# A change to a kernel

A Trainium2 kernel in Tile. Each change is traced through the code before it is run; then its result is given, and at the end why.

## The inputs

From the reference program:

~~~python
D_MODEL = 1024
BATCH = 1
SEQ = 256
DEPTH = 1
EPS = 1e-6
MLA_HEADS = 8
MLA_NOPE = 64
MLA_ROPE = 32
MLA_V = 64
MLA_QK = MLA_NOPE + MLA_ROPE
MLA_Q_LORA = 384
MLA_KV_LORA = 256
ROPE_THETA = 10000.0
Q_BLOCK = 128
GDN_HEADS = 8
GDN_DK = 64
GDN_DV = 64
CONV_WIDTH = 4
CHUNK = 64
MLA_OUT = MLA_HEADS * MLA_V
GDN_OUT = GDN_HEADS * GDN_DV
D_MIX = MLA_OUT + GDN_OUT
IN_SIZES = (MLA_Q_LORA, MLA_KV_LORA, MLA_ROPE,
            GDN_HEADS * GDN_DK, GDN_HEADS * GDN_DK, GDN_HEADS * GDN_DV,
            GDN_HEADS * GDN_DV, GDN_HEADS, GDN_HEADS)
IN_DIM = sum(IN_SIZES)
CONV_CH = 2 * GDN_HEADS * GDN_DK + GDN_HEADS * GDN_DV
N_EXPERTS = 32
TOP_K = 4
D_EXPERT = D_MODEL
SWIGLU_ALPHA = 1.702
SWIGLU_LIMIT = 7.0
EXPERT_BLOCK = 256
kernel_name = 'hybrid_mla_gdn_moe_adaln_block'
~~~

The reference program's inputs, by name, type and shape:

~~~text
x: float32 [1, 256, 1024]
c: float32 [1, 1024]
positions: int32 [1, 256]
ada_w: float32 [1, 1024, 6144]
ada_b: float32 [1, 6144]
norm1_g: float32 [1, 1024]
w_in: float32 [1, 1024, 2736]
q_norm_g: float32 [1, 384]
w_q_b: float32 [1, 384, 768]
kv_norm_g: float32 [1, 256]
w_kv_b: float32 [1, 256, 1024]
mla_out_g: float32 [1, 512]
conv_w: float32 [1, 4, 1536]
A_log: float32 [1, 8]
dt_bias: float32 [1, 8]
gdn_norm_g: float32 [1, 64]
w_out: float32 [1, 1024, 1024]
norm2_g: float32 [1, 1024]
router_w: float32 [1, 1024, 32]
router_b: float32 [1, 32]
w_gate_up: float32 [1, 32, 1024, 2048]
b_gate_up: float32 [1, 32, 2048]
w_down: float32 [1, 32, 1024, 1024]
b_down: float32 [1, 32, 1024]
final_g: float32 [1024]
~~~

## The kernel

This version passes the check below. Parts that the changes do not touch are left out, as marked.

~~~python
import numpy as np
from contextlib import ExitStack
import concourse.bass as bass
import concourse.tile as tile
from concourse import mybir
from concourse._compat import with_exitstack
F32 = mybir.dt.float32
F32R = mybir.dt.float32r
I32 = mybir.dt.int32
BF16 = mybir.dt.bfloat16
AF = mybir.ActivationFunctionType
OP = mybir.AluOpType
# ... lines 13 to 15 left out
T = 256
EPS = 1e-6
NE = 32
CAP = 64
BIG = 3.0e38
_COLS = {}
_n = 0
# ... lines 23 to 30 left out
def constants():
# ... lines 32 to 65 left out
    base = np.array([sum(w for r, _, w in ITEMS if r == q) for q in range(NE)], np.float32)
# ... lines 67 to 104 left out
class Arena:
    def __init__(self, t, places):
        self.t, self.places, self.holes = t, list(places), []
    def add(self, t, cols):
        self.holes.append((t, 0, cols))
    def alloc(self, n, low=False):
        if self.places:
            return Buf(self.t, self.places.pop(0), n)
# ... lines 113 to 116 left out
        at = lo if low else hi - n
        self.holes.remove((t, lo, hi))
        for h in ((t, lo, at), (t, at + n, hi)):
            if h[2] > h[1]:
                self.holes.append(h)
        return Buf(t, at, n)
    def free(self, *bufs):
        for b in bufs if not self.places else ():
            t, lo, hi = b.t, b.at, b.at + b.n
            for h in list(self.holes):
                if h[0] is t and h[2] == lo:
                    lo = h[1]
                    self.holes.remove(h)
                elif h[0] is t and h[1] == hi:
                    hi = h[2]
                    self.holes.remove(h)
            self.holes.append((t, lo, hi))
    def take(self, b):
        t, lo, hi = next(h for h in self.holes if h[0] is b.t and h[1] <= b.at and b.at + b.n <= h[2])
        self.holes.remove((t, lo, hi))
        self.holes += [h for h in ((t, lo, b.at), (t, b.at + b.n, hi)) if h[2] > h[1]]
    def room(self, n):
        return sum((h[2] - h[1]) // n for h in self.holes)
class Buf:
    def __init__(self, t, at, n):
        self.t, self.at, self.n = t, at, n
        self.ap = t[:, at:at + n]
    def __getitem__(self, k):
        return self.ap[k]
    def r(self, *a, **k):
        return self.ap.rearrange(*a, **k)
class Rot:
    def __init__(self, mem, n, bufs):
        self.b = [mem.alloc(n) for _ in range(bufs)]
        self.mem, self.i = mem, 0
    def __call__(self):
        self.i += 1
        return self.b[self.i % len(self.b)].ap
    def free(self):
        self.mem.free(*self.b)
ARENA = 34816
PLACES = [3072, 7680, 20480, 15360, 9552, 25088, 6656, 21760, 10240, 0, 26112, 28160, 17056, 31744, 22528, 23040, 32768, 4608, 19456, 5120, 13824, 11264, 512, 25088, 7680, 2560, 16384, 18432, 29440, 20480, 2048, 27136, 7168, 4608, 3584, 14336, 8192, 22528, 26112, 27136, 11264, 3584, 6656, 19456, 5632, 2048, 25088, 26624, 32256, 28160, 512, 10240, 7680, 1024, 11264, 3072, 27136, 4608, 10240, 18432, 4608, 18432, 30720, 9216, 8192, 20480, 21504, 6656, 29696, 27136, 2048, 28160, 7680, 31744, 3072, 29184, 3584, 2048, 25088, 22784, 26368, 22528, 26112, 23040, 23552, 24576, 24064]
NSLOT = 6
NSMALL = 4062
STATIC = 2
GWAYS = [(0, "P"), (1, "A"), (2, "P"), (3, "A")]
LAND = [11, 13, 12, 19, 0, 6, 9, 10, 7, 14, 15, 18, 8, 17, 16, 5, 3, 1, 2, 4]
ITEMS = [(r, 0, CAP) for r in range(STATIC)]
_kinds = {"D": [(r, h, CAP >> h) for r in range(2, 6) for h in range(2)], "A": [(r, 0, CAP) for r in range(6, 18)],
          "B": [(r, 0, CAP // 2) for r in range(18, NE)]}
# ... lines 167 to 181 stand in the diff
    nc = tc.nc
    cst = ctx.enter_context(tc.tile_pool(name="cst", bufs=1))
    slots = ctx.enter_context(tc.tile_pool(name="slots", bufs=1))
    ps = ctx.enter_context(tc.tile_pool(name="ps", bufs=1, space=PSUM)).tile([128, 4096], F32, name="ps")
    mem = Arena(cst.tile([128, ARENA], F32, name="arena"), PLACES)
    al, fr = mem.alloc, mem.free
    def bank(i, n=1):
        return ps[:, 512 * i:512 * (i + n)]
    with tc.high_priority(offset=-15):
        class Banks:
            def __init__(self, *ids):
                self.ids, self.i = ids, 0
            def __call__(self, name=None):
                self.i += 1
                return bank(self.ids[(self.i - 1) % len(self.ids)])
        smalls = cst.tile([128, NSMALL], F32, name="smalls")
        used = [0]
    def sm(name, n):
        at = used[0]
        used[0] += n
        assert used[0] <= NSMALL
        return smalls[:, at:at + n]
    def c3(name, *shape):
        ap = sm(name, int(np.prod(shape)))
        if len(shape) == 1:
            return ap
        if len(shape) == 2:
            return ap.rearrange("p (a b) -> p a b", a=shape[0])
        return ap.rearrange("p (a b c) -> p a b c", a=shape[0], b=shape[1])
    def bcast_row(ap, n):
        return bass.AP(tensor=ap.tensor, offset=ap.offset, ap=[[0, 128], [1, n]])
    def bc(ap, *shape):
        return ap.to_broadcast([ap.shape[0]] + list(shape))
    with tc.high_priority(offset=-247):
        V, S, PE, G = nc.vector, nc.scalar, nc.tensor, nc.gpsimd
        eps_t = sm("eps_t", 1)
# ... lines 218 to 224 left out
    def rstd(dst, src, scale):
        XA(dst, src, AF.Ln, bias=eps_t, scale=scale)
        XA(dst, dst, AF.Exp, scale=-0.5)
# ... lines 228 to 231 left out
    def mm3(o, a, b, start, stop):
        PE.matmul(o, a[0], b[0], start=start, stop=False, skip_group_check=True)
        PE.matmul(o, a[0], b[1], start=False, stop=False, skip_group_check=True)
        PE.matmul(o, a[1], b[0], start=False, stop=stop, skip_group_check=True)
    def split(hi, lo, src, eng=None):
        last_hi[0] = S.activation(hi, src, AF.Copy)
        (eng or V).tensor_tensor(lo, src, f32(hi), op=OP.subtract)
    cT = sm("cT", 8)
    nc.sync.dma_start(cT, A["c"])
    posi = cst.tile([128, T], I32, name="posi")
    nc.scalar.dma_start(posi, bcast_row(A["positions"], T))
    K = cst.tile([128, NCONST], F32, name="K")
    nc.scalar.dma_start(K[:, 0:129], A["consts"][:, 0:129])
    early = sm("early", 1137)
    vec, vc, dg = early[:, 0:128], early[:, 128:241], early[:, 241:497]
    pmSs = [early[:, 497:625], early[:, 625:753]]
    rw = early[:, 753:1009].rearrange("p (k e) -> p k e", k=8)
    gg, egs = early[:, 1009:1073], early[:, 1073:1137].rearrange("p (a t h) -> p a t h", a=4, t=2)
    nc.scalar.dma_start(vec, A["vec"])
    xb = al(2048)
    xt = xb.r("p (t d) -> p t d", t=2)
# ... lines 253 to 255 left out
    def load_head(g):
        k0, n = GR[g]
        c = slice(k0 * 128, (k0 + n) * 128)
        b = []
        for a in range(2):
            w = al(1024 * n, low=True)
# ... lines 262 to 264 left out
            b.append(w)
        for lo, hi in ((0, 1024), (1024, 1712)):
            w = al((hi - lo) * n, low=True)
            nc.sync.dma_start(w.r("p (k n) -> p k n", k=n), A["w_in"][c, lo:hi].rearrange("(k p) n -> p k n", p=128))
            b.append(w)
# ... lines 270 to 272 left out
    gates = sm("gates", 16)
    nc.sync.dma_start(gates, bcast_row(A["gates"], 16))
    nc.sync.dma_start(gg, bcast_row(A["gdn_norm_g"], 64))
    def kc(name):
        lo, hi = _COLS[name]
        return K[:, lo:hi]
    with tc.high_priority(offset=-35):
        ident = kc("ident")
        lt, leb, bones, tri = kc("lt"), kc("leb"), kc("bones"), kc("tri")
        cmask, le64, iota = kc("cmask"), kc("le64"), kc("iota")
        ones = sm("ones", 128)
# ... lines 284 to 292 left out
        XA(dst, src, AF.Exp, scale=-1.0)
        XA(dst, dst, AF.Ln, bias=1.0)
        XA(dst, dst, AF.Exp, scale=-1.0)
# ... lines 296 to 303 left out
        with tc.manual_schedule(engines={mybir.EngineType.Activation}):
# ... lines 305 to 315 left out
        V.tensor_scalar(kk, ang, 0.15915494309189535, MAGIC, op0=OP.mult, op1=OP.add)
        V.tensor_scalar(kk, kk, MAGIC, None, op0=OP.subtract)
# ... lines 318 to 357 left out
    def modulate_head(g):
        k0, n = GR[g]
        bufs = heads_[g]
# ... lines 361 to 377 left out
    def project_head(g):
        k0, n = GR[g]
        bufs = heads_[g]
# ... lines 381 to 411 left out
    with tc.high_priority(offset=-120):
# ... lines 413 to 417 left out
        bgu = sm("bgu", 512)
# ... lines 419 to 434 left out
        S.activation(ac, src, AF.Identity, scale=cwc[:, 3, m:m + 1])
        for s in (1, 2, 3):
            V.scalar_tensor_tensor(ac[:, s:256], src[:, 0:256 - s], cwc[:, 3 - s, m:m + 1], ac[:, s:256], op0=OP.mult, op1=OP.add)
    with tc.high_priority(offset=430):
        QNb = al(2048)
        QN = QNb.r("p (m s t) -> p m s t", m=4, s=2)
        G4 = Banks(0, 1, 2)
    for m in range(4):
# ... lines 443 to 446 left out
        sg = QN[:, m].rearrange("p s t -> p (s t)")
        if m < 2:
            last = S.activation(sg, ac, AF.Silu)
# ... lines 450 to 473 left out
        for dst, lo, sc in ((kk2, 0, -1.0), (kinv, 0, 0.5), (rq, 16, -0.5)):
            XA(dst.rearrange("p t h -> p (t h)"), ln2[:, lo:lo + 16], AF.Exp, scale=sc)
    with tc.high_priority(offset=120):
        V.tensor_scalar(rq, rq, 0.125, None, op0=OP.mult)
        t2.free()
        t2 = Rot(mem, 512, 2)
    with tc.high_priority(offset=4):
# ... lines 481 to 485 left out
        V.tensor_tensor(e2, e2, e1, op=OP.min)
# ... lines 487 to 489 left out
        XA(beta, bv, AF.Exp, scale=-1.0)
        V.tensor_scalar(beta, beta, 1.0, None, op0=OP.add)
        V.reciprocal(beta, beta)
        XA(e2, e2, AF.Ln, bias=1.0)
        V.scalar_tensor_tensor(e2, e1, 0.0, e2, op0=OP.max, op1=OP.add)
# ... lines 495 to 499 left out
        V.tensor_tensor(bhf, bhf, kk2, op=OP.mult)
        gha = gh.rearrange("p t q m -> p (t q m)")
        pg = lb()
# ... lines 503 to 524 left out
    def over(ap):
# ... lines 526 to 562 left out
    VC = VCb.r("p (m t) -> p m t", m=4)
# ... lines 564 to 571 left out
    with tc.high_priority(offset=-10):
        gslot = [slots.tile([128, 2048], F32, name=f"gs{i}", tag=f"slot{i}") for i in range(NSLOT - 2, NSLOT)]
        cols = c3("cols", 3, 8)
        gt1c, sh2c, G2c = cols[:, 0], cols[:, 1], cols[:, 2]
# ... lines 576 to 590 left out
                    (V if way == "V" else G).scalar_tensor_tensor(acc, b, cs[:, k:k + 1], acc, op0=OP.mult, op1=OP.add)
                else:
                    (V if way == "V" else G).tensor_scalar(acc, b, cs[:, k:k + 1], None, op0=OP.mult)
# ... lines 594 to 655 left out
        V.tensor_tensor(X0b.r(g16, g=16), MDb.r(g16, g=16), kc("neg16")[:, None, :].to_broadcast([128, 16, 32]), op=OP.mult)
        G.tensor_tensor(off.r(g16, g=16), MDb.r(g16, g=16), kc("lev16")[:, None, :].to_broadcast([128, 16, 32]), op=OP.mult)
# ... lines 658 to 662 left out
    with tc.high_priority(offset=247):
        for i in range(1, 16):
            pr = X1b[:, 0:i * i].rearrange("p (c j) -> p c j", c=i)
# ... lines 666 to 689 left out
    for t in range(2):
        cl = slice(256 * t, 256 * t + 256)
        p = Gh[t]()
        for h in range(8):
            for c in range(2):
                lo, up = slice(64 * c, 64 * c + 32), slice(64 * c + 32, 64 * c + 64)
                ch = slice(256 * t + 32 * h, 256 * t + 32 * h + 32)
                PE.matmul(p[up, 32 * h:32 * h + 32], MT[t][lo, h * 64 + 32:h * 64 + 64], TNb[lo, ch], start=True, stop=True,
                          tile_position=(64 * c, 64 * c + 32))
        for c in range(2):
            up = slice(64 * c + 32, 64 * c + 64)
            S.activation(PPb[up, cl], p[up, 0:256], AF.Copy)
        p = Gh[t]()
        for h in range(8):
            for c in range(2):
                lo, up = slice(64 * c, 64 * c + 32), slice(64 * c + 32, 64 * c + 64)
                ch = slice(256 * t + 32 * h, 256 * t + 32 * h + 32)
                PE.matmul(p[lo, 32 * h:32 * h + 32], PPb[up, ch], TTb[up, ch], start=True, stop=True,
                          tile_position=(64 * c + 32, 64 * c))
# ... lines 709 to 715 left out
    with tc.issue_after(inv16.ins):
        for m in range(0, 4, 2):
            ac, sg = VC[:, m:m + 2].rearrange("p m t -> p (m t)"), tv()
# ... lines 719 to 750 left out
    with tc.issue_after(inv16.ins):
        for t in range(2):
            sg = tv()
# ... lines 754 to 757 left out
    with tc.high_priority(offset=-183):
# ... lines 759 to 762 left out
        V.scalar_tensor_tensor(G2c, G2c, 1.0, n2c, op0=OP.add, op1=OP.mult)
        rw2 = c3("rw2", 8, NE)
# ... lines 765 to 774 left out
    with tc.high_priority(offset=-235):
        ob, og, kS = XXb, [X0b.ap, X1b.ap], off
# ... lines 777 to 802 left out
        V.tensor_tensor(h8(vn[t][r]), h8(pu[r]), along(bhf[r, t]), op=OP.mult)
# ... lines 804 to 884 left out
    with tc.high_priority(offset=120):
        for t in range(2):
            L = 128 * (t + 1)
            for m in range(4):
# ... lines 889 to 906 left out
                pt = ptr()[:, 0:2 * L]
# ... lines 908 to 928 left out
    with tc.high_priority(offset=-183):
        for t in range(2):
# ... lines 931 to 942 left out
            p = bank(t)
            for m in range(4):
                PE.transpose(p[:, m * 128:(m + 1) * 128], on2[:, m * 128:(m + 1) * 128], ident)
            pm4 = p.rearrange("p (m t) -> p m t", m=4)
            split(cH[:, 4:8, t * 128:(t + 1) * 128], cL[:, 4:8, t * 128:(t + 1) * 128], pm4)
    pmx = [bank(0), bank(1), bank(2), bank(3)]
# ... lines 949 to 954 left out
    def addend(k, dc, start, stop):
        c = slice(dc * 128, dc * 128 + 128)
        mm3(mix(dc), (wsp[k][0][:, c], wsp[k][1][:, c]), (cH[:, k], cL[:, k]), start, stop)
    for n, k in enumerate((4, 5, 6, 7, 0, 1, 2, 3)):
        w = FS[2 + n % 3]
        split(w[:, 0:1024], w[:, 1024:2048], wob[k].ap, G if n < 4 else V)
# ... lines 961 to 963 left out
    fr(*wob.values())
    x2T = xT
    pl, pq2 = bank(4), bank(5)
    for dc in range(8):
# ... lines 968 to 973 left out
        js = slice(32 * j, 32 * j + 32)
        PE.matmul(pl[js, 0:256], rw2[:, dc], x2T[:, dc], start=dc < 4, stop=dc > 3, tile_position=(0, 32 * j))
        PE.matmul(pq2[js, 0:256], ones[:, 0:32], sq, start=dc < 4, stop=dc > 3, tile_position=(0, 32 * j))
    with tc.high_priority(offset=180):
        plS, pqS = t2()[:, 0:256], t2()[:, 0:256]
        S.activation(plS, pl[:, 0:256], AF.Copy)
        V.tensor_copy(pqS, pq2[:, 0:256])
        p = bank(6)
    with tc.high_priority(offset=-260):
        for t in range(2):
            PE.matmul(p[:, 64 + t:65 + t], pqS[:, t * 128:(t + 1) * 128], kc("rep4")[:, 0:1], start=True, stop=True)
            routed = PE.matmul(p[:, t * NE:(t + 1) * NE], plS[:, t * 128:(t + 1) * 128], kc("rep4"), start=True, stop=True)
    r2 = sm("r2", 2)
    rstd(r2, p[:, 64:66], 1.0 / D)
    lg, l2, M, W = c3("lg", 2, NE), c3("l2", 2, NE), c3("M", 2, NE), c3("W", 2, NE)
# ... lines 989 to 991 left out
    with tc.high_priority(offset=117):
        bd, gt2 = early[:, 0:1024], K[:, 129:641]
        nc.sync.dma_start(bd[NE:2 * NE], A["b_down"])
    with tc.high_priority(offset=-138):
        for b in range(2):
            p, c = bank(7), slice(b * 512, (b + 1) * 512)
            PE.matmul(p, ones, gacc[:, c], start=True, stop=True)
            S.activation(gt2[b * 64:b * 64 + 64], p[b * 64:b * 64 + 64], AF.Copy)
            V.tensor_tensor(bd[NE:2 * NE, c], bd[NE:2 * NE, c], p[NE:2 * NE], op=OP.mult)
    with tc.high_priority(offset=-240):
        fr(*accs)
# ... lines 1003 to 1007 left out
        fr(XXb, zb, qhb, khb, vtb, oTb)
    with tc.high_priority(offset=-25):
        trib, onesb = K[:, 963:1027].bitcast(BF16), early[:, 1024:1088].bitcast(BF16)
        Mb = early[:, 1088:1120].bitcast(BF16).rearrange("p (t e) -> p t e", t=2)
        G.tensor_copy(trib, tri)
        G.tensor_copy(onesb, ones)
        v8, nm, den = c3("v8", 2, 8), sm("nm", 2), sm("den", 2)
# ... lines 1015 to 1020 left out
    def spin(n, after, o=bank(2)):
        for _ in range(n):
            with tc.issue_after(after.ins):
                after = PE.matmul(o, ident, bgu, start=True, stop=True)
    spin(2, routed)
    V.tensor_tensor(Mb, l2, lg, op=OP.not_equal)
    pb = Banks(4, 5, 6, 7)
    pp, pq = pb("ppos"), bank(3)
# ... lines 1029 to 1031 left out
    V.tensor_tensor(M, l2, lg, op=OP.not_equal)
    pw = c3("posw", 2, 2, NE)
    V.scalar_tensor_tensor(pw[:, :, 0], pp[:, 0:2 * NE].rearrange("p (t e) -> p t e", t=2), 1.0, M, op0=OP.add, op1=OP.mult)
    px = Banks(0, 1)
    xb = al(2048)
    xt = xb.r("p (t d) -> p t d", t=2)
    for t in range(2):
        for q in range(2):
            p = px()
            for d in range(4):
# ... lines 1042 to 1050 stand in the diff
            return slice(r, r + 1)
        if r not in regs:
            regs[r] = nc.sync.value_load(idx[0:1, r:r + 1], min_val=0, max_val=NE - 1)
        return bass.ds(regs[r], 1)
    def pump(static=False):
        free = []
        while len(free) < len(chunks) and mem.room(2048) > 0 and not (static and chunks[len(free)][1] >= STATIC):
            free.append(al(2048, low=True))
        for b in [free[i] for i in LAND] if static else free:
            kind, r, k = chunks.pop(0)
            if kind == "gu":
                nc.sync.dma_start(b.ap, A["w_gate_up"][expert(r), k * 128:(k + 1) * 128, :].rearrange("a p n -> (a p) n"))
            elif r == ITEMS[-1][0]:
                na = 4 if k == 3 else 8
                for a in range(0, 8, na):
                    for h in range(2):
                        nc.sync.dma_start(b.r("p (a h n) -> p a h n", a=8, h=2)[:, a:a + na, h],
                                          A["w_down"][expert(r), a * 128:(a + na) * 128, h * 512 + k * 128:h * 512 + (k + 1) * 128].rearrange("e (a p) n -> p (e a) n", p=128))
            else:
# ... lines 1070 to 1088 stand in the diff
            at = (posB if half else pos)[:, t, r:r + 1] if r >= STATIC else pw[:, t, 0, r:r + 1]
            to, num = o[:, t], (iota if r >= STATIC else kc("iota1"))[:, 0:w]
            if twice and w < CAP:
                to, num = to.rearrange("p (c s) -> p c s", c=2), num[:, None, :].to_broadcast([128, 2, w])
            eng.tensor_scalar(to, num, at, sc[:, t], op0=OP.is_equal, op1=OP.mult)
    r2t = r2.rearrange("p (t a) -> p t a", t=2)
    def cols_of(n):
# ... lines 1096 to 1199 stand in the diff
        V.tensor_copy(bfrom, po[:, 64:64 + NE])
        V.tensor_copy(bto, po[:, 128:128 + NE])
        kb, ob, slot1 = c3("kb", 2, NE), c3("ob", 2, NE), c3("slot1", 2, NE)
        V.tensor_tensor(slot1, pos, kc("base")[:, None, :].to_broadcast([128, 2, NE]), op=OP.subtract)
        V.tensor_scalar(mr, slot1, 0.0, None, op0=OP.is_ge)
        V.tensor_scalar(kb, slot1, 64.0, None, op0=OP.is_ge)
        for k in (128.0, 192.0):
            V.scalar_tensor_tensor(kb, slot1, k, kb, op0=OP.is_ge, op1=OP.add)
        V.scalar_tensor_tensor(slot1, kb, -64.0, slot1, op0=OP.mult, op1=OP.add)
        V.tensor_scalar(slot1, slot1, 1.0, None, op0=OP.add)
        V.tensor_tensor(ob, kb, bfrom[:, None, :].to_broadcast([128, 2, NE]), op=OP.add)
        V.tensor_scalar(ob, ob, 1.0, None, op0=OP.add)
        V.tensor_tensor(ob, ob, mr, op=OP.mult)
        V.tensor_scalar(ob, ob, 1.0, None, op0=OP.subtract)
        brank, boh, bexp = sm("brank", 1), sm("boh", NE), sm("bexp", 1)
        e = slice(0, NE)
        V.tensor_scalar(boh[e], bto[e], kc("ecol")[e], 0.0, op0=OP.is_le, op1=OP.add, accum_out=brank[e])
        V.tensor_scalar(boh[e], iota[e, 0:NE], brank[e], None, op0=OP.is_equal)
# ... lines 1218 to 1239 stand in the diff
    def weights():
        V.tensor_scalar(nm, v8[:, :, 0], -1.0, None, op0=OP.mult)
        for t in range(2):
            S.activation(W[:, t], lg[:, t], AF.Exp, bias=nm[:, t:t + 1])
            V.scalar_tensor_tensor(W[:, t], W[:, t], 1.0, M[:, t], op0=OP.mult, op1=OP.mult, accum_out=den[:, t:t + 1])
            V.reciprocal(den[:, t:t + 1], den[:, t:t + 1])
            V.tensor_scalar(W[:, t], W[:, t], den[:, t:t + 1], None, op0=OP.mult)
        for t in range(2):
            PE.matmul(pq[:, 0:NE], onesb, Mb[:, t], start=t == 0, stop=t == 1)
        for t in range(2):
            PE.matmul(pq[0:NE, NE:NE + 1], Mb[:, t], onesb[:, 0:1], start=t == 0, stop=t == 1)
        V.tensor_copy(pw[:, :, 1], W)
    places(0, weights)
# ... lines 1253 to 1259 stand in the diff
        if k < 7:
            fetch1(0, k + 1)
        if k:
# ... lines 1263 to 1323 stand in the diff
    ss3, rs = fin[:, 256:264].rearrange("p (t k) -> p t k", t=2), fin[:, 264:266]
    def cols4(ap, k):
        return ap.rearrange("p (h k n) -> p h k n", h=2, k=4)[:, :, k]
    def residual(k):
        for t in range(2):
            xa = cols4(xs[t].ap, k)
            V.tensor_tensor(xa, cols4(xt[:, t], k), cols4(ps[:, 1024 * t:1024 * t + 1024], k), op=OP.add)
            sq = fin[:, 384 * t:384 * t + 256].rearrange("p (h n) -> p h n", h=2)
# ... lines 1332 to 1335 left out
            G.tensor_tensor(cols4(ots[t].ap, k), xa, cols4(fgb, k), op=OP.mult)
    def store():
        for t in range(2):
            V.tensor_reduce(rs[:, t:t + 1], ss3[:, t], axis=AX.X, op=OP.add)
            rstd(rs[:, t:t + 1], rs[:, t:t + 1], 1.0 / D)
            for b in range(2):
                o = ots[t][:, b * 512:(b + 1) * 512]
                if b:
                    S.activation(o, o, AF.Copy, scale=rs[:, t:t + 1])
# ... lines 1345 to 1351 stand in the diff
        S.preload_act_table_set("natural_log_exp_and_others")
        def down4(k):
            wb = chunk["dn", ITEMS[-1][0], k]
            w = wb.r("p (a h n) -> p a h n", a=8, h=2)
            p = pb("pdn")
            for f in range(8):
                h, q = divmod(f, 4)
                for b in range(2):
                    o = b * 64 + f % na * ml
# ... lines 1361 to 1367 stand in the diff
            if k < 3:
                down4(k + 1)
# ... lines 1370 to 1387 stand in the diff
            e = bass.ds(e, 1)
            for k in range(8):
                nc.sync.dma_start(wsl[k].ap, A["w_gate_up"][e, k * 128:(k + 1) * 128, :].rearrange("a p n -> (a p) n"))
            for k in range(4):
                nc.sync.dma_start(wsl[8 + k].r("p (a n) -> p a n", a=2),
                                  A["w_down"][e, k * 256:(k + 1) * 256, :].rearrange("e (a p) n -> p (e a) n", p=128))
            V.tensor_scalar(bm, ob, ctr, None, op0=OP.is_equal)
            for t in range(2):
                V.scalar_tensor_tensor(br, bm[:, t], 1.0, slot1[:, t], op0=OP.mult, op1=OP.mult, accum_out=bs[:, t:t + 1])
                V.scalar_tensor_tensor(br, bm[:, t], 1.0, wr[:, t], op0=OP.mult, op1=OP.mult, accum_out=bw[:, t:t + 1])
                V.tensor_scalar(oh[:, t], iota, 1.0, bs[:, t:t + 1], op0=OP.add, op1=OP.is_equal)
                V.tensor_scalar(pw[:, t], oh[:, t, None, :].to_broadcast([128, 2, CAP]), bw[:, t:t + 1], None, op0=OP.mult)
                V.tensor_scalar(oh[:, t], oh[:, t], r2[:, t:t + 1], None, op0=OP.mult)
            V.tensor_scalar(br, bto, ctr, None, op0=OP.is_gt)
            V.scalar_tensor_tensor(br, bfrom, ctr, br, op0=OP.is_le, op1=OP.mult)
            V.scalar_tensor_tensor(br, br, 1.0, permr, op0=OP.mult, op1=OP.mult, accum_out=bsel)
            V.tensor_scalar(bsel4, kc("quart"), bsel, None, op0=OP.mult)
            V.tensor_scalar(ctr, ctr, 1.0, None, op0=OP.add)
            p = pb("pgx")
            for k in range(8):
                for t in range(2):
                    PE.matmul(p[:, k * 64:(k + 1) * 64], xt[:, t, k * 128:(k + 1) * 128], oh[:, t], start=t == 0, stop=t == 1)
            for k in range(8):
                S.activation(xg[:, k], p[:, k * 64:(k + 1) * 64], AF.Identity, bias=sh2c[:, k:k + 1], scale=G2c[:, k:k + 1])
            pgu = [pb("pgate"), pb("pup")]
            for a in range(2):
                for h in range(2):
                    j = 2 * a + h
                    o = pgu[a][h * 64:(h + 1) * 64, :]
                    PE.matmul(o, bc(bsel4[:, j:j + 1], 64), bgu, start=True, stop=False, tile_position=(0, h * 64))
                    for k in range(8):
                        PE.matmul(o, xg[:, k], wsl[k][:, j * 512:(j + 1) * 512], start=False, stop=k == 7,
                                  tile_position=(0, h * 64))
            up = swiglu(pgu, mt2)
# ... lines 1422 to 1434 stand in the diff
                h, q = divmod(f, 4)
                w = wsl[8 + f // 2].r("p (a n) -> p a n", a=2)[:, f % 2]
# ... lines 1437 to 1443 stand in the diff
                    r = slice(b * 64, b * 64 + 64)
                    PE.matmul(py[t][b], pt[r, t * 128:(t + 1) * 128], ye[r, :], start=False, stop=False, skip_group_check=True)
# ... lines 1446 to 1452 stand in the diff
    import concourse.bacc as _bacc
    from concourse.bass_utils import run_bass_kernel_spmd as _run
    nc = _bacc.Bacc("TRN2", target_bir_lowering=False, num_devices=1)
    arrays, aps = {}, {}
    for name, a in layout(**inputs).items():
        arrays[f"in_{name}_dram"] = a
        aps[name] = nc.dram_tensor(f"in_{name}_dram", a.shape, mybir.dt.from_np(a.dtype), kind="ExternalInput").ap()
    o = nc.dram_tensor("out_0_dram", (T, D), F32, kind="ExternalOutput").ap()
# ... lines 1461 to 1464 left out
~~~

## The check

Each version is built for the chip and then run in the instruction-level simulator with its race detector on. The run must end, and the outputs must be finite and agree with the reference within bounds. A version can fail by a data race, a semaphore race, a deadlock, NaN or inf, wrong values, a read of memory that it has not written, or a refusal by the build. The simulator fills memory that was never written with NaN and refuses most reads of bytes that still belong to an earlier tile. Tile gives a tile its slot at its first write; tiles of one tag take their slots in the order in which the code first writes them, while other ready work may be reordered; a deadlock over slots is found when the kernel is built.

## Change 1, to the kernel above

~~~diff
--- before.py
+++ after.py
@@ -167,15 +167,19 @@
 for _k in "BDBADBAADBAADBABB":
     ITEMS += [_kinds[_k].pop(0) for _ in range(2)]
 assert not any(_kinds.values())
+UNITS = []
+for _n, (_r, _, _) in enumerate(ITEMS):
+    if UNITS and ITEMS[UNITS[-1][0]][0] == _r:
+        UNITS[-1].append(_n)
+    else:
+        UNITS.append([_n])
 def plan_chunks():
     use = []
-    def add(kind, n):
-        use.extend(c for c in ((kind, ITEMS[n][0], k) for k in range(8 if kind == "gu" else 4)) if c not in use)
-    for n in range(len(ITEMS) + 1):
-        if n < len(ITEMS):
-            add("gu", n)
-        if n:
-            add("dn", n - 1)
+    for u in range(len(UNITS) + 1):
+        if u < len(UNITS):
+            use += [("gu", ITEMS[UNITS[u][0]][0], k) for k in range(8)]
+        if u:
+            use += [("dn", ITEMS[UNITS[u - 1][0]][0], k) for k in range(4)]
     return use
 @with_exitstack
 def tile_hybrid_layer(ctx: ExitStack, tc: tile.TileContext, A, out: bass.AP):
@@ -1042,9 +1046,7 @@
                 PE.transpose(p[:, d * 128:(d + 1) * 128], x2T[:, 4 * q + d, t * 128:(t + 1) * 128], ident)
             S.activation(xt[:, t, q * 512:(q + 1) * 512], p, AF.Copy)
     fr(xTb)
-    chunks, chunk, last = plan_chunks(), {}, {}
-    for n, (r, _, _) in enumerate(ITEMS):
-        last[r] = n
+    chunks, chunk = plan_chunks(), {}
     regs = {}
     def expert(r):
         if r < STATIC:
@@ -1070,19 +1072,20 @@
                 nc.sync.dma_start(b.r("p (a n) -> p a n", a=2),
                                   A["w_down"][expert(r), k * 256:(k + 1) * 256, :].rearrange("e (a p) n -> p (e a) n", p=128))
             chunk[kind, r, k] = b
-    xgb = [al(1024)]
+    xgb, yr, mt = Buf(mem.t, 25088, 1024), [Buf(mem.t, 22528, 512).ap, Buf(mem.t, 26112, 512).ap], Buf(mem.t, 23040, 2048)
+    mt2 = [mt[:, i * 512:(i + 1) * 512] for i in range(4)]
+    mt2b = mt2[0:2] + [early[:, 0:512], early[:, 512:768]]
     ohb = K[:, 707:963]
-    pwb = [al(256) for _ in range(2)]
-    pwTr = Rot(mem, 256, 2)
-    mt2 = Rot(mem, 512, 4)
-    kept = [xb, xgb[0], *pwb, *pwTr.b, *mt2.b]
+    pwb, pwt = rw2.rearrange("p k e -> p (k e)"), posi.bitcast(F32)
+    mem.places = []
     mem.holes = [(mem.t, 0, ARENA)]
-    for b in kept:
+    for b in (xb, xgb, Buf(mem.t, 22528, 512), Buf(mem.t, 26112, 512), mt):
         mem.take(b)
     for i in range(NSLOT):
         mem.add(slots.tile([128, 2048], F32, name=f"ws{i}", tag=f"slot{i}"), 2048)
     pump(static=True)
-    PW, XT, PWT, ACT, YE = {}, {}, {}, {}, {}
+    PW, XT = pwb.rearrange("p (t n) -> p t n", t=2), xgb.r("p (k n) -> p k n", k=8)
+    ACT = {}
     oh = ohb.rearrange("p (t n) -> p t n", t=2)
     def hot(eng, o, r, half, w, twice, sc):
         for t in range(2):
@@ -1096,104 +1099,102 @@
         at = ITEMS[n - 1][2] if n % 2 else 0
         return slice(at, at + ITEMS[n][2])
     def places(b, between=lambda: None):
-        PW[b] = pwb[b % 2].r("p (t n) -> p t n", t=2)
-        XT[b] = xgb[b % 2].r("p (k n) -> p k n", k=8)
-        for eng, dst in ((V, oh), (G, PW[b])):
+        for eng, dst in ((V, oh), (G, PW)):
             if eng is G:
                 between()
             for i, (r, half, w) in enumerate(ITEMS[2 * b:2 * b + 2]):
                 c = cols_of(2 * b + i) if eng is V else slice(i * CAP, (i + 1) * CAP)
                 hot(eng, dst[:, :, c], r, half, w, eng is G, r2t if eng is V else (wr if r >= STATIC else W)[:, :, r:r + 1])
-    def fetch(b, k, o, c):
+    def fetch(k, o, c):
         for t in range(2):
             PE.matmul(o, xt[:, t, k * 128:(k + 1) * 128], oh[:, t, c], start=t == 0, stop=t == 1)
-        S.activation(XT[b][:, k, c], o, AF.Identity, bias=sh2c[:, k:k + 1], scale=G2c[:, k:k + 1])
+        S.activation(XT[:, k, c], o, AF.Identity, bias=sh2c[:, k:k + 1], scale=G2c[:, k:k + 1])
     def gather(b):
-        places(b)
         n = cols_of(2 * b + 1).stop
         for q in range(2):
             p = pb("pgx")
             for k in range(4 * q, 4 * q + 4):
-                fetch(b, k, p[:, k % 4 * n:k % 4 * n + n], slice(0, n))
-    def swiglu(pgu, mt2=mt2, rows=128):
-        gt = mt2()[0:rows]
+                fetch(k, p[:, k % 4 * n:k % 4 * n + n], slice(0, n))
+    def swiglu(pgu, bufs, rows=128):
+        gt, sg, up = [b[0:rows] for b in bufs[0:3]]
         V.tensor_scalar(gt, pgu[0], 7.0, None, op0=OP.min)
-        sg = mt2()[0:rows]
         S.activation(sg, gt, AF.Sigmoid, scale=1.702)
-        up = mt2()[0:rows]
         V.tensor_scalar(up, pgu[1], 7.0, -7.0, op0=OP.min, op1=OP.max)
         V.scalar_tensor_tensor(up, up, 1.0, gt, op0=OP.add, op1=OP.mult)
         V.tensor_mul(up, up, sg)
         return up
-    def gate_up(n, before=lambda k: None, after=lambda k: None):
-        e, _, m = ITEMS[n]
-        xg, xc = XT[n // 2], cols_of(n)
-        pgu = [pb("pgate"), pb("pup")] if m == CAP else [pb("pgu")]
-        nj = 128 // m
-        def four(x, w, start, stop):
+    def bufs_of(u, n):
+        return mt2b if n > UNITS[u][0] else mt2
+    def gate_up(u, before=lambda k: None, after=lambda k: None):
+        e, parts = ITEMS[UNITS[u][0]][0], []
+        for n in UNITS[u]:
+            m = ITEMS[n][2]
+            pgu, nj = [pb("pgate"), pb("pup")] if m == CAP else [pb("pgu")], 128 // m
+            parts.append((n, m, pgu, [(pgu[j // nj][j % nj * m:j % nj * m + m, :], j % nj * m) for j in range(4)]))
+        for n, m, _, o in parts:
             for j in range(4):
-                c = j % nj * m
-                PE.matmul(pgu[j // nj][c:c + m, :], x(j), w(j), start=start, stop=stop, tile_position=(0, c))
-        for j in range(4):
-            c, r = j % nj * m, slice(32 * j, 32 * j + 32)
-            PE.matmul(pgu[j // nj][c:c + m, :], bc(permr[r, e:e + 1] if e >= STATIC else ident[r, 32 * j + e:32 * j + e + 1], m), bgu[r],
-                      start=True, stop=False, tile_position=(32 * j, c))
+                r = slice(32 * j, 32 * j + 32)
+                PE.matmul(o[j][0], bc(permr[r, e:e + 1] if e >= STATIC else ident[r, 32 * j + e:32 * j + e + 1], m), bgu[r],
+                          start=True, stop=False, tile_position=(32 * j, o[j][1]))
         for k in range(8):
             before(k)
             w = chunk["gu", e, k]
-            four(lambda j: xg[:, k, xc], lambda j: w[:, j * 512:(j + 1) * 512], False, k == 7)
-            if n == last[e]:
-                fr(w)
-                after(k)
-                pump()
-        ACT[n] = swiglu(pgu) if m == CAP else swiglu([pgu[0][0:64], pgu[0][64:128]], rows=64)
-    def transp(n):
-        b, i = n // 2, n % 2
-        p, m = pb("pat"), 2 * ITEMS[n][2]
+            for n, m, _, o in parts:
+                for j in range(4):
+                    PE.matmul(o[j][0], XT[:, k, cols_of(n)], w[:, j * 512:(j + 1) * 512], start=False, stop=k == 7, tile_position=(0, o[j][1]))
+            fr(w)
+            after(k)
+            pump()
+        for n, m, pgu, _ in parts:
+            ACT[n] = swiglu(pgu, bufs_of(u, n)) if m == CAP else swiglu([pgu[0][0:64], pgu[0][64:128]], bufs_of(u, n), rows=64)
+    def transp(u):
+        for n in UNITS[u]:
+            p, m = pb("pat"), 2 * ITEMS[n][2]
+            for k in range(4):
+                PE.transpose(p[:, k * m:(k + 1) * m], ACT[n][:, k * 128:(k + 1) * 128], ident[0:m, 0:m])
+            at = bufs_of(u, n)[3][:, 0:4 * m]
+            S.activation(at, p[:, 0:4 * m], AF.Copy)
+            ACT[n] = at
+            if n % 2:
+                p = pb("ppw")
+                for t in range(2):
+                    PE.transpose(p[:, t * 128:(t + 1) * 128], PW[:, t], ident)
+                S.activation(pwt, p[:, 0:256], AF.Copy)
+    def down(u):
+        e, parts = ITEMS[UNITS[u][0]][0], []
+        for n in UNITS[u]:
+            m = ITEMS[n][2]
+            parts.append((n, m, CAP // m, pb("pdn"), ACT[n].rearrange("p (q h s) -> p q h s", q=4, h=2)))
         for k in range(4):
-            PE.transpose(p[:, k * m:(k + 1) * m], ACT[n][:, k * 128:(k + 1) * 128], ident[0:m, 0:m])
-        at = mt2()[:, 0:4 * m]
-        S.activation(at, p[:, 0:4 * m], AF.Copy)
-        ACT[n] = at
-        if n % 2:
-            p = pb("ppw")
-            for t in range(2):
-                PE.transpose(p[:, t * 128:(t + 1) * 128], PW[b][:, t], ident)
-            PWT[n // 2] = pwTr()
-            S.activation(PWT[n // 2], p[:, 0:256], AF.Copy)
-    def down(n):
-        e, _, m = ITEMS[n]
-        at = ACT[n].rearrange("p (q h s) -> p q h s", q=4, h=2)
-        p = pb("pdn")
-        na = CAP // m
-        for f in range(8):
-            h, q = divmod(f, 4)
-            w = chunk["dn", e, f // 2].r("p (a n) -> p a n", a=2)[:, f % 2]
+            w = chunk["dn", e, k]
+            for n, m, na, p, at in parts:
+                for f in (2 * k, 2 * k + 1):
+                    h, q = divmod(f, 4)
+                    for b in range(2):
+                        c = b * 64 + f % na * m
+                        PE.matmul(p[c:c + m, :], at[:, q, h], w.r("p (a n) -> p a n", a=2)[:, f % 2, b * 512:(b + 1) * 512],
+                                  start=f < na, stop=f >= 8 - na, tile_position=(0, c))
+            fr(w)
+            pump()
+        for n, _, _, p, _ in parts:
             for b in range(2):
-                c = b * 64 + f % na * m
-                PE.matmul(p[c:c + m, :], at[:, q, h], w[:, b * 512:(b + 1) * 512],
-                          start=f < na, stop=f >= 8 - na, tile_position=(0, c))
-            if f % 2 and n == last[e]:
-                fr(chunk["dn", e, f // 2])
-                pump()
-        if n % 2 == 0:
-            YE[n // 2] = [yr[0](), yr[0]()]
-        for b in range(2):
-            r = slice(b * 64, b * 64 + 64)
-            V.tensor_mul(YE[n // 2][b][n % 2 * 64:n % 2 * 64 + 64], p[r], gt2[r])
-    def scatter(m):
+                r = slice(b * 64, b * 64 + 64)
+                V.tensor_mul(yr[b][n % 2 * 64:n % 2 * 64 + 64], p[r], gt2[r])
+    def scatter():
         for t in range(2):
             for b in range(2):
-                PE.matmul(py[t][b], PWT[m][:, t * 128:(t + 1) * 128], YE[m][b], start=False, stop=False, skip_group_check=True)
+                PE.matmul(py[t][b], pwt[:, t * 128:(t + 1) * 128], yr[b], start=False, stop=False, skip_group_check=True)
     def blocks():
         mr = c3("mr", 2, NE)
         V.tensor_scalar(mr, pos, 0.0, None, op0=OP.is_ge)
+        yield
         po = pb("poff")
         for t in range(2):
             PE.matmul(po[0:NE, 0:1], mr[:, t], ones[:, 0:1], start=t == 0, stop=t == 1)
         nbt, nb = sm("nbt", 4), sm("nb", 1)
         V.tensor_tensor(nbt[0:NE], po[0:NE, 0:1].to_broadcast([NE, 4]), kc("thr")[0:NE], op=OP.is_gt)
         V.tensor_reduce(nb[0:NE], nbt[0:NE], axis=AX.X, op=OP.add)
+        yield
         PE.matmul(po[:, 64:64 + NE], bc(nb[0:NE], 128), tri[0:NE, 0:NE], start=True, stop=True)
         PE.matmul(po[:, 128:128 + NE], bc(nb[0:NE], 128), leb[0:NE, 0:NE], start=True, stop=True)
         bfrom, bto = sm("bfrom", NE), sm("bto", NE)
@@ -1218,22 +1219,26 @@
         PE.matmul(po[e, 192:192 + NE], bc(kc("ecol")[e], NE), perm[e], start=True, stop=True)
         V.tensor_tensor(boh[e], boh[e], po[e, 192:192 + NE], op=OP.mult)
         V.tensor_reduce(bexp[e], boh[e], axis=AX.X, op=OP.add)
+        yield
         PE.matmul(po[0:1, 256:256 + NE], bexp[e], ident[e, e], start=True, stop=True)
         bidx = cst.tile([1, NE + 1], I32, name="bidx")
         V.tensor_copy(bidx[:, 0:NE], po[0:1, 256:256 + NE])
         V.tensor_copy(bidx[:, NE:NE + 1], bto[0:1, NE - 1:NE])
         ctr = sm("ctr", 1)
         V.memset(ctr, 0.0)
-        return bfrom, bto, ob, slot1, bidx, ctr
+        over.extend((bfrom, bto, ob, slot1, bidx, ctr))
+        yield
     NI = len(ITEMS)
     def ranks():
         V.scalar_tensor_tensor(krow, pq[:, 0:NE], 64.0, kc("krow"), op0=OP.mult, op1=OP.add)
         V.scalar_tensor_tensor(kcol[0:NE], pq[0:NE, NE:NE + 1], 64.0, kc("kcol")[0:NE], op0=OP.mult, op1=OP.add)
         V.tensor_scalar(junk[0:NE], krow[0:NE], kcol[0:NE], 0.0, op0=OP.is_gt, op1=OP.add, accum_out=rank[0:NE])
         V.tensor_scalar(perm[0:NE], iota[0:NE, 0:NE], rank[0:NE], None, op0=OP.is_equal)
-        pi = pb("pidx")
+        yield
+        pi = bank(2)
         PE.matmul(pi[0:1, 0:NE], kc("ecol")[0:NE], perm[0:NE], start=True, stop=True)
         V.tensor_copy(idx, pi[0:1, 0:NE])
+        yield
     krow, kcol = sm("krow", NE), sm("kcol", 1)
     junk, rank, perm = sm("junk", NE), sm("rank", 1), sm("perm", NE)
     idx = cst.tile([1, NE], I32, name="idx")
@@ -1253,7 +1258,7 @@
     pg = [pb("pgx"), pb("pgx")]
     def fetch1(i, k):
         at = 256 * i + k // 2 * 64
-        fetch(0, k, pg[k % 2][:, at:at + 64], slice(i * CAP, (i + 1) * CAP))
+        fetch(k, pg[k % 2][:, at:at + 64], slice(i * CAP, (i + 1) * CAP))
     def before(k):
         if k == 0:
             fetch1(0, 0)
@@ -1263,61 +1268,67 @@
             fetch1(1, k - 1)
         if k == 7:
             fetch1(1, 7)
-        if k == 0:
-            ranks()
-    def late(k):
-        if k == 7:
-            xgb.append(al(1024))
-            yr.append(Rot(mem, 512, 2))
+        if k in (0, 1):
+            next(ranking)
+    def by_rank():
+        pT, pr = pb("ppwT"), pb("prank")
+        for t in range(2):
+            PE.transpose(pT[0:2 * NE, t * 128:(t + 1) * 128], pw[:, t].rearrange("p a e -> p (a e)"), ident)
+        V.tensor_copy(pwT[0:2 * NE], pT[0:2 * NE, 0:256])
+        PE.matmul(pr[:, 128:128 + NE], kc("rep")[0:NE], perm[0:NE], start=True, stop=True)
+        V.tensor_copy(permr, pr[:, 128:128 + NE])
+        V.tensor_tensor(perm2[0:2 * NE].rearrange("p (a r) -> p a r", a=2), permr[0:2 * NE, None, :].to_broadcast([2 * NE, 2, NE]),
+                        kc("half")[0:2 * NE, :, None].to_broadcast([2 * NE, 2, NE]), op=OP.mult)
+        yield
+        for t in range(2):
+            PE.matmul(pr[:, t * 64:(t + 1) * 64], pwT[0:2 * NE, t * 128:(t + 1) * 128], perm2[0:2 * NE], start=True, stop=True)
+        prv = pr[:, 0:128].rearrange("p (t a r) -> p a t r", t=2, a=2)
+        V.tensor_scalar(pos, prv[:, 0], 1.0, None, op0=OP.subtract)
+        V.tensor_copy(wr, prv[:, 1])
+        V.tensor_scalar(posB, pos, -float(CAP), None, op0=OP.add)
+        yield
+    pwT, perm2, permr = sm("pwT", 256), sm("perm2", 2 * NE), sm("permr", NE)
+    pos, wr, posB = c3("pos", 2, NE), c3("wr", 2, NE), c3("posB", 2, NE)
+    py = [[bank(2 * t + b) for b in range(2)] for t in range(2)]
+    def bias():
+        for t in range(2):
+            for b in range(2):
+                PE.matmul(py[t][b], pwT[NE:2 * NE, t * 128:(t + 1) * 128], bd[NE:2 * NE, b * 512:(b + 1) * 512], start=True, stop=False, skip_group_check=True)
     def gain(k):
         if k == 0:
             fg.extend([al(1024), al(1024)])
             nc.sync.dma_start(fg[1][0:1], A["final_g"])
-    yr, fg = [], []
-    gate_up(0, before)
-    pT = pb("ppwT")
-    for t in range(2):
-        PE.transpose(pT[0:2 * NE, t * 128:(t + 1) * 128], pw[:, t].rearrange("p a e -> p (a e)"), ident)
-    pwT = sm("pwT", 256)
-    V.tensor_copy(pwT[0:2 * NE], pT[0:2 * NE, 0:256])
-    perm2 = sm("perm2", 2 * NE)
-    pr = pb("prank")
-    PE.matmul(pr[:, 128:128 + NE], kc("rep")[0:NE], perm[0:NE], start=True, stop=True)
-    permr = sm("permr", NE)
-    V.tensor_copy(permr, pr[:, 128:128 + NE])
-    V.tensor_tensor(perm2[0:2 * NE].rearrange("p (a r) -> p a r", a=2), permr[0:2 * NE, None, :].to_broadcast([2 * NE, 2, NE]),
-                    kc("half")[0:2 * NE, :, None].to_broadcast([2 * NE, 2, NE]), op=OP.mult)
-    for t in range(2):
-        PE.matmul(pr[:, t * 64:(t + 1) * 64], pwT[0:2 * NE, t * 128:(t + 1) * 128], perm2[0:2 * NE], start=True, stop=True)
-    pos, wr = c3("pos", 2, NE), c3("wr", 2, NE)
-    prv = pr[:, 0:128].rearrange("p (t a r) -> p a t r", t=2, a=2)
-    V.tensor_scalar(pos, prv[:, 0], 1.0, None, op0=OP.subtract)
-    V.tensor_copy(wr, prv[:, 1])
-    posB = c3("posB", 2, NE)
-    V.tensor_scalar(posB, pos, -float(CAP), None, op0=OP.add)
-    py = [[bank(2 * t + b) for b in range(2)] for t in range(2)]
-    def bias():
-        for t in range(2):
-            for b in range(2):
-                PE.matmul(py[t][b], pwT[NE:2 * NE, t * 128:(t + 1) * 128], bd[NE:2 * NE, b * 512:(b + 1) * 512], start=True, stop=False, skip_group_check=True)
-    transp(0)
-    for n in range(1, NI):
-        if n % 2 == 0:
-            gather(n // 2)
-        gate_up(n, after={1: late, NI - 4: gain}.get(n, lambda k: None))
-        if n == 1:
-            bias()
-        if n == 3:
-            bfrom, bto, ob, slot1, bidx, ctr = blocks()
-        down(n - 1)
-        transp(n)
-        if n % 2 == 0:
-            scatter(n // 2 - 1)
-        if n == NI - 3:
-            for b in range(2):
-                p = pb("pfg")
-                PE.matmul(p, ones[0:1], fg[1][0:1, b * 512:(b + 1) * 512], start=True, stop=True)
-                S.activation(fg[0][:, b * 512:(b + 1) * 512], p, AF.Copy)
+    fg, over = [], []
+    ranking, ranked, blocking = ranks(), by_rank(), blocks()
+    NU, done = len(UNITS), None
+    with tc.manual_schedule(engines={mybir.EngineType.PE, mybir.EngineType.SP}):
+        for u in range(NU):
+            b = UNITS[u][-1] // 2
+            def between(k):
+                if u == 0:
+                    before(k)
+                if u == 1 and k in (1, 4):
+                    next(ranked)
+                if u == 4 and k in (1, 3, 5, 7):
+                    next(blocking)
+                if done is not None and k == 1:
+                    scatter()
+            gate_up(u, between, gain if UNITS[u][0] == NI - 4 else lambda k: None)
+            if u == 1:
+                bias()
+            if UNITS[u][-1] % 2 and b + 1 < NI // 2:
+                places(b + 1)
+                gather(b + 1)
+            if u:
+                down(u - 1)
+            done = u - 1 if u and UNITS[u - 1][-1] % 2 else None
+            transp(u)
+            if u == NU - 3:
+                for b in range(2):
+                    p = pb("pfg")
+                    PE.matmul(p, ones[0:1], fg[1][0:1, b * 512:(b + 1) * 512], start=True, stop=True)
+                    S.activation(fg[0][:, b * 512:(b + 1) * 512], p, AF.Copy)
+    bfrom, bto, ob, slot1, bidx, ctr = over
     fgb = fg[0].ap
     xs, ots = [al(1024) for _ in range(2)], [al(1024) for _ in range(2)]
     fin = al(1024)
@@ -1345,7 +1356,7 @@
                 else:
                     V.tensor_scalar(o, o, rs[:, t:t + 1], None, op0=OP.mult)
                 nc.sync.dma_start(out[t * 128:(t + 1) * 128, b * 512:(b + 1) * 512], o)
-    at, m, ml = ACT[NI - 1].rearrange("p (q h s) -> p q h s", q=4, h=2), NI // 2 - 1, ITEMS[-1][2]
+    at, ml = ACT[NI - 1].rearrange("p (q h s) -> p q h s", q=4, h=2), ITEMS[-1][2]
     na = CAP // ml
     with tc.manual_schedule(engines={mybir.EngineType.Activation}):
         S.activation(ss3[:, 0, 0:1], ACT[NI - 1][:, 0:1], AF.Square)
@@ -1361,7 +1372,7 @@
                     PE.matmul(p[o:o + ml, 0:128], at[:, q, h], w[:, f, b], start=f < na, stop=f >= 8 - na, tile_position=(0, o))
             for b in range(2):
                 r, c = slice(b * 64, b * 64 + 64), slice(k * 128, (k + 1) * 128)
-                V.tensor_mul(YE[m][b][64:128, c], p[r, 0:128], gt2[r, c])
+                V.tensor_mul(yr[b][64:128, c], p[r, 0:128], gt2[r, c])
             fr(wb)
         down4(0)
         for k in range(4):
@@ -1370,18 +1381,17 @@
             c = slice(k * 128, (k + 1) * 128)
             for t in range(2):
                 for b in range(2):
-                    PE.matmul(py[t][b][:, c], PWT[m][:, t * 128:(t + 1) * 128], YE[m][b][:, c], start=False, stop=False, skip_group_check=True)
+                    PE.matmul(py[t][b][:, c], pwt[:, t * 128:(t + 1) * 128], yr[b][:, c], start=False, stop=False, skip_group_check=True)
             residual(k)
         store()
     def overflow():
         wsl = [al(2048) for _ in range(12)]
-        mt2, yr = Rot(mem, 512, 4), al(512)
         bm, bs = sm("bm", 2 * NE).rearrange("p (t e) -> p t e", t=2), sm("bs", 2)
         bw, bsel, bsel4 = sm("bw", 2), sm("bsel", 1), sm("bsel4", 4)
         br = sm("br", NE)
         oh = ohb[:, 0:128].rearrange("p (t s) -> p t s", t=2)
-        pw = pwb[0][:, 0:256].rearrange("p (t a s) -> p t a s", t=2, a=2)
-        xg = xgb[0][:, 0:512].rearrange("p (k s) -> p k s", k=8)
+        pw = pwb.rearrange("p (t a s) -> p t a s", t=2, a=2)
+        xg = xgb[:, 0:512].rearrange("p (k s) -> p k s", k=8)
         nblocks = nc.values_load(bidx[0:1, NE:NE + 1], min_val=0, max_val=NE)
         with tc.For_i(0, nblocks, 1) as it:
             e = nc.sync.value_load(bidx[0:1, bass.ds(it, 1)], min_val=0, max_val=NE - 1)
@@ -1422,13 +1432,13 @@
             p = pb("pat")
             for k in range(4):
                 PE.transpose(p[:, k * 128:(k + 1) * 128], up[:, k * 128:(k + 1) * 128], ident)
-            at = mt2()
+            at = mt2[3]
             S.activation(at, p, AF.Copy)
             at = at.rearrange("p (q h s) -> p q h s", q=4, h=2)
             p = pb("ppw")
             for t in range(2):
                 PE.transpose(p[:, t * 128:(t + 1) * 128], pw[:, t].rearrange("p a s -> p (a s)"), ident)
-            pt = pwTr()
+            pt = pwt
             S.activation(pt, p[:, 0:256], AF.Copy)
             p = pb("pdn")
             for f in range(8):
@@ -1437,7 +1447,7 @@
                 for b in range(2):
                     PE.matmul(p[b * 64:(b + 1) * 64, :], at[:, q, h], w[:, b * 512:(b + 1) * 512],
                               start=f == 0, stop=f == 7, tile_position=(0, b * 64))
-            ye = yr.ap
+            ye = yr[0]
             V.tensor_mul(ye, p, gt2)
             for t in range(2):
                 for b in range(2):
@@ -1446,7 +1456,7 @@
             for k in range(4):
                 residual(k)
             store()
-        fr(*wsl, *mt2.b, yr)
+        fr(*wsl)
     table.clear()
     overflow()
 def kernel(**inputs):
~~~

### Trace

1. Hunks in order.
 - `UNITS` and `plan_chunks`: items of one rank are grouped, and the chunk order is formed per unit.
 - `last` is removed.
 - Buffers: `xgb`, `yr`, `mt` become fixed arena ranges. `pwb` becomes `rw2`, `pwt` becomes `posi`, `mt2b` takes columns 0 to 767 of `early`, and `mem.places = []`.
 - `places`, `fetch`, `gather`, `swiglu`: `PW` and `XT` become single buffers.
 - `gate_up`, `transp`, `down` run per unit.
 - `blocks`, `ranks`, `by_rank` become generators. `pi` moves to `bank(2)`.
 - `before` calls `next(ranking)` at k of 0 and 1.
 - The main loop runs under `manual_schedule` for PE and SP, with a new order of calls.
 - The tail and `overflow` use the single buffers.

2. Units. `ITEMS` begins with ranks 0 and 1. The first letter "B" then gives ranks 18 and 19, and "D" gives rank 2 with both halves. So `UNITS` starts [0], [1], [2], [3], [4, 5]. The chunk list is gu of rank 0 (8), gu of rank 1 (8), dn of rank 0 (4), then gu of rank 18 (8), then dn of rank 1. Chunk index 20 is `("gu", 18, 0)`.

3. Do the fixed ranges overlap each other or `xb`? The ranges are 22528 to 23040 (`yr[0]`), 23040 to 25088 (`mt`), 25088 to 26112 (`xgb`), and 26112 to 26624 (`yr[1]`). They are disjoint. Reading `PLACES` back from its end by the old allocations (four `mt2`, two `pwTr`, two `pwb`, one `xgb`) puts `xb` at 2048 to 4096. The free holes of 2048 columns are then one in 0 to 2048, nine in 4096 to 22528, four in 26624 to 34816, and six slot tiles. That makes 20, equal to the length of `LAND`. The space closes.

4. Are the borrowed small buffers dead? `rw2` is 8 × 32 = 256 columns, and its printed reads are the `pl` matmuls before routing. `posi` is 256 words. `early[:, 0:1024]` is `bd`, read by `bias()` at u = 1. The first unit with two items is u = 4, so `mt2b` writes `early` only after that. The second item has m = 32, so its transposed data needs 4 × 64 = 256 columns, which is the width of `early[:, 512:768]`. These hold.

5. The name `over` was a function and is now rebound to a list by `fg, over = [], []`. `over.extend` runs in the generator at u = 4, after the rebinding. No printed later line calls the function.

6. Banks: at u = 0 the two `pgx` banks plus `pgate` and `pup` fill banks 4 to 7, and `pi` sits in bank 2, whose `py` group is started later by `bias()`. At u = 1, `pgate`, `pup`, `pT`, `pr` are four banks. At u = 4, three outputs plus `po` are four. No partial sum is overwritten there.

7. Who writes `idx` before it is read? The only printed write is `V.tensor_copy(idx, pi[0:1, 0:NE])` in `ranks`. The old `before` ran all of `ranks()` at k == 0. Now `ranks` has a first `yield` after `perm`, and the copy stands behind it. `if k in (0, 1): next(ranking)` therefore runs only the `krow` to `perm` part at k = 0, and the `idx` copy at k = 1.

8. What happens between those two calls? In `gate_up`, trip k = 0 runs `before(0)`, then the matmuls, then `fr(w)`, `after(k)`, and `pump()`.
 - `mem.places` is empty, so `free` really returns the 2048 columns, and `mem.room(2048)` becomes 1.
 - `pump()` has no `static` guard here. It pops chunk 20, `("gu", 18, 0)`.
 - `expert(18)` is not below `STATIC` and 18 is not in `regs`, so it issues `nc.sync.value_load(idx[0:1, 18:19], ...)`.
 - This stands before the write of `idx` in program order.

9. Could the scheduler mend this? Tile tracks dependencies in the order in which the code traces the instructions. A read traced before the write makes the later copy wait for the read, not the reverse. SP is also under `manual_schedule`, which keeps the code's order. The tile `idx` comes from `cst` with its own name, and no printed line writes it earlier. So the load reads bytes never written. At k = 1 the copy comes, but the register for rank 18 has already been loaded and cached in `regs`.

10. A second place: the single `PW`. At u = 1, `UNITS[1][-1]` is 1, so `places(1)` rewrites `PW` for batch 1 before `transp(1)`. That `transp` does `PE.transpose(p[...], PW[:, t], ident)` for item 1, which belongs to batch 0. `pwt` thus holds batch 1's places when the batch 0 outputs in `yr` are scattered. The old code had `PW[b]` per batch and transposed it before the next `places`. This gives finite, wrong sums.

11. A third place: at u = 4, `down(3)` fills `yr` and sets `done = 3`. `transp(4)` then overwrites `pwt`, since item 5 is odd, and the scatter for unit 3 runs only inside `gate_up(5)`. Its places belong to another batch again.

12. Other places, briefly. `mt2[3]` holds the transposed activations until `down`, and the next `swiglu` touches only `mt2[0]` to `mt2[2]`, so that order is sound. `ranking` is called twice for two yields, `ranked` twice for two, and `blocking` four times for four, so no generator is exhausted. In `overflow`, `mt2` as a list and `mt2[3]` are consistent.

13. Weighing. The read of `idx` at u = 0, k = 0 is certain on every schedule and comes before any expert output, and the simulator fills unwritten memory with NaN and counts such reads. The wrong scatter weights are also certain but would show only in the final comparison. The build could object to the tile without a first write instead, which is less likely than the report of an unwritten read. The forecast is that the version fails first by reading `idx` before it is written, with wrong values as the next fault.

Verdict before the run: it reads memory that it has not written, or goes out of bounds (chance of passing: 4 in 100).

### Result

The version read memory that it had not written, or went out of bounds.

~~~text
RuntimeError: Attempt to read data for sbuf tensor idx_2171 (id: 29) accessed memory that's uninitialized
~~~

## Trying a fix

Steps 8 and 9 found this fault; the message's `idx_2171` is `idx`. A repair must run the second `next(ranking)` before the first non-static `pump()`, here through `after(k)`. Steps 10 and 11 name two further ordering faults, on `PW` and `pwt`, mended in the same loop.

~~~diff
--- before.py
+++ after.py
@@ -1269,5 +1269,5 @@
         if k == 7:
             fetch1(1, 7)
-        if k in (0, 1):
+        if k == 0:
             next(ranking)
     def by_rank():
@@ -1314,14 +1314,17 @@
                 if done is not None and k == 1:
                     scatter()
-            gate_up(u, between, gain if UNITS[u][0] == NI - 4 else lambda k: None)
+            gate_up(u, between, {0: lambda k: k or next(ranking), NI - 4: gain}.get(UNITS[u][0], lambda k: None))
             if u == 1:
                 bias()
+            if u:
+                down(u - 1)
+            done = u - 1 if u and UNITS[u - 1][-1] % 2 else None
+            if done is not None and len(UNITS[u]) > 1:
+                scatter()
+                done = None
+            transp(u)
             if UNITS[u][-1] % 2 and b + 1 < NI // 2:
                 places(b + 1)
                 gather(b + 1)
-            if u:
-                down(u - 1)
-            done = u - 1 if u and UNITS[u - 1][-1] % 2 else None
-            transp(u)
             if u == NU - 3:
                 for b in range(2):
~~~

The copy into `idx` is now traced after the matmuls of k = 0 and before `pump()`. `PW` is transposed before `places(b + 1)` rewrites it, and a two-item unit scatters the previous batch before `transp` replaces `pwt`. Arena allocations keep their order, and each generator is still advanced as often as it yields. The main risk is another fault in the reused buffers or in left-out lines, hidden by the early stop. Chance of passing: 80 in 100.

The patched version passed the check.

The run confirms that the patched version passes; it was not run on a chip. The patch cures the early read and, by the code, both ordering faults, though no run tested any hunk alone. It gives up placing `places(b + 1)` and `gather(b + 1)` ahead of `down(u - 1)` and `transp(u)`, and, at two-item units, the scatter inside the next `gate_up`. A second `pwt` buffer could have kept that scatter's place.

## Why change 1 failed

The deciding rule is that Tile takes dependencies in the order in which the code traces the instructions: a read traced ahead of the only printed write cannot receive its value. In the old kernel `ranks()` ran whole at k = 0, ahead of any pump inside `gate_up`; the static pump before it stops ahead of the first chunk that needs `idx`. By the code a chip would also take an arbitrary expert index and keep it in `regs` (not run).

The trace in hindsight. The forecast of the failure was right. Step 8 decided it, on the chunk order of step 2 and the split found in step 7. The recount agrees: 1 + 9 + 4 + 6 = 20 places, and two, two and four yields. Step 9 leans in part on an assumed reading of `manual_schedule`; the result bears out the early read but not that reasoning. The faults of steps 10 and 11 also stand in the code but were not reached by the failing run.

To carry over. When a function is split into yielded pieces, list each reader of the function's results that is traced between two pieces, including indirect ones such as a prefetch pump that loads a register, and check that the write it needs is traced before it.
